# A change to a kernel

A Trainium2 kernel in raw Bass for eight cores. Each change is traced through the code before it is run; then its result is given, and at the end why.

## The inputs

From the reference program:

~~~python
D_MODEL = 1024
BATCH = 2
SEQ = 8192
DEPTH = 1
PLE_DIM = 256
D_MIX = D_MODEL
RET_HEADS = 4
RET_HEAD_DIM = 128
RET_WIDTH = RET_HEADS * RET_HEAD_DIM
RET_CHUNK = 128
MLA_HEADS = 8
MLA_NOPE_DIM = 64
MLA_ROPE_DIM = 32
MLA_QK_DIM = MLA_NOPE_DIM + MLA_ROPE_DIM
MLA_V_DIM = 64
MLA_Q_LORA = 384
MLA_KV_LORA = 256
Q_BLOCK = 128
IN_COLS = 4 * RET_WIDTH + MLA_Q_LORA + MLA_KV_LORA + MLA_ROPE_DIM
D_FF = ((8 * D_MODEL // 3 + 255) // 256) * 256
ROPE_BASE = 10000.0
EPS = 1e-6
def setup_inputs(seed: int = 0) -> dict:
    key = jax.random.key(seed)
    ks = jax.random.split(key, 24)
    L = DEPTH
    def nrm(k, shape, fan_in):
        return jax.random.normal(k, shape, jnp.float32) * (fan_in ** -0.5)
    def gain(k, shape):
        return 1.0 + 0.05 * jax.random.normal(k, shape, jnp.float32)
    return {
        "x": jax.random.normal(ks[0], (BATCH, SEQ, D_MODEL), jnp.float32),
        "p": jax.random.normal(ks[1], (DEPTH, BATCH, SEQ, PLE_DIM), jnp.float32),
        "positions": jnp.broadcast_to(jnp.arange(SEQ, dtype=jnp.int32)[None], (BATCH, SEQ)),
        "pre_mix_norm": gain(ks[2], (L, D_MODEL)),
        "w_in": nrm(ks[3], (L, D_MODEL, IN_COLS), D_MODEL),
        "ret_gn_w": gain(ks[4], (L, RET_WIDTH)),
        "mla_q_norm": gain(ks[5], (L, MLA_Q_LORA)),
        "w_uq": nrm(ks[6], (L, MLA_Q_LORA, MLA_HEADS * MLA_QK_DIM), MLA_Q_LORA),
        "mla_kv_norm": gain(ks[7], (L, MLA_KV_LORA)),
        "w_ukv": nrm(ks[8], (L, MLA_KV_LORA, MLA_HEADS * (MLA_NOPE_DIM + MLA_V_DIM)), MLA_KV_LORA),
        "w_o": nrm(ks[9], (L, D_MIX, D_MODEL), D_MIX),
        "post_mix_norm": gain(ks[10], (L, D_MODEL)),
        "pre_ffn_norm": gain(ks[11], (L, D_MODEL)),
        "w_gate": nrm(ks[12], (L, D_MODEL, D_FF), D_MODEL),
        "w_up": nrm(ks[13], (L, D_MODEL, D_FF), D_MODEL),
        "w_down": nrm(ks[14], (L, D_FF, D_MODEL), D_FF),
        "post_ffn_norm": gain(ks[15], (L, D_MODEL)),
        "w_ple_proj": nrm(ks[16], (L, PLE_DIM, D_MODEL), PLE_DIM),
        "ple_norm": gain(ks[17], (L, D_MODEL)),
        "w_ple_gate": nrm(ks[18], (L, D_MODEL, D_MODEL), D_MODEL),
        "b_ple_gate": 0.02 * jax.random.normal(ks[19], (L, D_MODEL), jnp.float32),
    }
~~~

## The kernel

This version passes the check below. Parts that the changes do not touch are left out, as marked.

~~~python
import contextlib
import math
import numpy as np
import concourse.bass as bass
import concourse.mybir as mybir
from concourse.bass_utils import run_bass_kernel_spmd
F32 = mybir.dt.float32
BF16 = mybir.dt.bfloat16
I32 = mybir.dt.int32
AF = mybir.ActivationFunctionType
ALU = mybir.AluOpType
D = 1024
S = 8192
NBLK = 64
NG = 8
NCH = 16
NOWN = 16
INC = 2720
# ... lines 19 to 25 left out
class Arena:
# ... lines 27 to 29 left out
        self.top = 0
    def f32(self, cols):
        off = self.top
        self.top += cols
        assert self.top <= self.n, ("arena overflow", self.top, self.n)
        return self.t[:, off:off + cols]
    def bf(self, cols):
        return self.f32((cols + 1) // 2).bitcast(BF16)[:, 0:cols]
# ... lines 38 to 40 left out
    def __init__(self, e, sem, start=0):
        self.e = e
        self.sem = sem
# ... lines 44 to 49 left out
def build_program():
    nc = bass.Bass("TRN2", target_bir_lowering=False)
    def din(name, shape, dt=F32):
        return nc.dram_tensor(name, shape, dt, kind="ExternalInput").ap()
    x_all = din("x_all", [S, D])
    x_turned = din("x_turned", [NCH, 128, 8, 512])
    p_own = din("p_own", [NOWN * 128, 256])
    pos_all = din("pos_all", [128, NBLK], I32)
    chunk_end = din("chunk_end", [128, 8])
# ... lines 59 to 65 stand in the diff
    w_uq = din("w_uq", [384, 768])
    mla_kv_norm = din("mla_kv_norm", [256])
    w_ukv = din("w_ukv", [256, 1024])
    w_o = din("w_o", [D, D])
    post_mix_norm = din("post_mix_norm", [D])
    pre_ffn_norm = din("pre_ffn_norm", [D])
    w_gate = din("w_gate", [D, DFF])
    w_up = din("w_up", [D, DFF])
    w_down = din("w_down", [DFF, D])
# ... lines 75 to 84 left out
    def sem(name):
        return es.enter_context(nc.semaphore(name))
    A = Arena(es.enter_context(nc.sbuf_tensor("arena", [128, ACOLS], F32))[:, :], ACOLS)
    PS = es.enter_context(nc.psum_tensor("ps", [128, 4096], F32))[:, :]
    banks = [PS[:, i * 512:(i + 1) * 512] for i in range(8)]
    pairs = [PS[:, i * 1024:(i + 1) * 1024] for i in range(4)]
# ... lines 91 to 93 left out
    ident = A.bf(128)
# ... lines 95 to 110 left out
    cqnT = A.bf(3 * 2048)
    KT_A = A.bf(S)
    retT = A.bf(4 * 2048)
    m_ph12 = A.top
    m_attw = m_ph12 + 8192
    ck3 = ckvnT.rearrange("p (k t) -> p k t", k=2)
    cq3 = cqnT.rearrange("p (k t) -> p k t", k=3)
    rt3 = retT.rearrange("p (k t) -> p k t", k=4)
    w_in_sb = A.bf(8 * INC)
    w_in3 = w_in_sb.rearrange("p (k n) -> p k n", k=8)
    pmn = A.f32(8)
    XT = [A.bf(4096).rearrange("p (k t) -> p k t", k=8) for _ in range(2)]
    XS = [A.f32(1024) for _ in range(2)]
# ... lines 124 to 160 left out
    geps = [A.f32(4) for _ in range(2)]
# ... lines 162 to 164 left out
    Rsel = A.bf(512)
    ckvn = [A.bf(1024) for _ in range(2)]
    krs = [A.f32(128) for _ in range(2)]
    kr1 = A.f32(128)
    kr2 = A.f32(128)
# ... lines 170 to 176 stand in the diff
    che3 = che.rearrange("p (a s) -> p a s", a=2)
# ... lines 178 to 184 stand in the diff
    g_trig, a_trig, a_sx, v_st, a_sd, v_xr = sem("g_trig"), sem("a_trig"), sem("a_sx"), sem("v_st"), sem("a_sd"), sem("v_xr")
    p_rk, p_rv, p_ck, p_rq, p_rg, p_cq = sem("p_rk"), sem("p_rv"), sem("p_ck"), sem("p_rq"), sem("p_rg"), sem("p_cq")
    v_rk, v_ve, a_vm, v_ck, v_rq, v_cqn, v_pt = (sem("v_rk"), sem("v_ve"), sem("a_vm"), sem("v_ck"), sem("v_rq"),
                                                 sem("v_cqn"), sem("v_pt"))
    a_rc, a_rcq, a_sg, a_tc, a_tk, a_qk, a_gn, a_cq, a_ro = (sem("a_rc"), sem("a_rcq"), sem("a_sg"), sem("a_tc"), sem("a_tk"),
                                                             sem("a_qk"), sem("a_gn"), sem("a_cq"), sem("a_ro"))
    g_kb, g_qb, g_kr, g_T, g_ro, v_R = sem("g_kb"), sem("g_qb"), sem("g_kr"), sem("g_T"), sem("g_ro"), sem("v_R")
# ... lines 192 to 225 stand in the diff
        e.wait_ge(g_const, 1)
        def proj(n, c0, ncols, bank):
            xt = XT[(n // 4) % 2]
            t = slice((n % 4) * 128, (n % 4 + 1) * 128)
            for kc in range(8):
                ins = e.matmul(bank[:, 0:ncols], lhsT=xt[:, kc, t], rhs=w_in3[:, kc, c0:c0 + ncols], start=(kc == 0), stop=(kc == 7))
            return ins
        def project(n):
            c, s = n // 4, n % 4
            if s == 0:
                e.wait_ge(d_xT[c % 2], 16 * (c // 2 + 1))
            if s == 0:
                k0 = 0
                if c >= 1:
                    e.wait_ge(v_pt, c)
            elif s == 1:
                k0 = 6
                e.wait_ge(v_ck, 4 * c + 1)
            elif s == 2:
                k0 = 9
                e.wait_ge(v_cqn, c + 1)
            else:
                k0 = 13
                e.wait_ge(v_rk, 4 * c + 3)
            proj(n, 512, 512, banks[k0 % 4]).then_inc(p_rk, 1)
            if s == 0:
                if c >= 1:
                    e.wait_ge(v_rk, 4 * c)
            elif s == 1:
                e.wait_ge(v_rq, c + 1)
            elif s == 2:
                e.wait_ge(v_rk, 4 * c + 2)
            else:
                e.wait_ge(v_ve, 4 * c + 3)
            proj(n, 1024, 512, banks[(k0 + 1) % 4]).then_inc(p_rv, 1)
            if s == 0:
                if c >= 1:
                    e.wait_ge(v_ve, 4 * c)
            elif s == 1:
                e.wait_ge(a_sg, c + 1)
            elif s == 2:
                e.wait_ge(v_ve, 4 * c + 2)
            else:
                e.wait_ge(v_ck, 4 * c + 3)
            proj(n, 2432, 288, banks[(k0 + 2) % 4]).then_inc(p_ck, 1)
            if s == 0:
                if c >= 1:
                    e.wait_ge(v_ck, 4 * c)
                proj(n, 0, 512, banks[3]).then_inc(p_rq, 1)
                e.wait_ge(v_rk, 4 * c + 1)
                proj(n, 1536, 512, banks[0]).then_inc(p_rg, 1)
                e.wait_ge(v_ve, 4 * c + 1)
                proj(n, 2048, 384, banks[1]).then_inc(p_cq, 1)
        def update(n):
            c, s = n // 4, n % 4
            e.wait_ge(g_kb, n + 1)
            e.wait_ge(v_ve, n + 1)
# ... lines 283 to 287 left out
            if s >= 1:
                e.wait_ge(a_vm, 3 * c + s)
# ... lines 290 to 334 left out
        def turn_cq(c):
# ... lines 336 to 338 left out
            for k in range(3):
                ins = e.transpose(out=t6[:, k * 128:(k + 1) * 128], in_=cqn[:, k * 128:(k + 1) * 128], identity=ident)
            ins.then_inc(p_tcq, 1)
        def turn_out(c):
            t6 = banks[6].bitcast(BF16)
            e.wait_ge(a_cq, min(c + 2, NCH))
            e.wait_ge(g_ro, c + 1)
# ... lines 346 to 356 stand in the diff
                turn_latent(c - 1)
            if s == 1:
                if c >= 1:
# ... lines 360 to 369 left out
        e.wait_ge(g_pad, 1)
        e.wait_ge(a_pad, 4)
        for ib in range(NOWN):
            ins = e.transpose(out=banks[ib // 4][:, (ib % 4) * 128:(ib % 4 + 1) * 128], in_=pad[:, ib, :], identity=identf)
            if ib % 4 == 3:
                ins.then_inc(p_pad, 1)
        e.wait_ge(a_tc, NCH)
        turn_out(NCH - 1)
    def act_stage1(e):
        ca.e = e
        e.wait_ge(d_misc, 64)
# ... lines 381 to 385 left out
        def squares(n):
            e.wait_ge(d_x[n % 2], 16 * (n // 2 + 1))
            e.activation(out=XS[n % 2], in_=XS[n % 2], func=AF.Square, accum_out=xss[:, n:n + 1]).then_inc(a_sx, 1)
        def tables(c):
            t = CS[c % 2]
            e.wait_ge(g_trig, c + 1)
            if c >= 2:
                e.wait_ge(v_rk, 4 * c - 4)
                e.wait_ge(v_rq, c - 1)
                e.wait_ge(g_kr, c - 1)
            e.activation(out=t[:, 0:320], in_=TD, func=AF.Sin, scale=-2 * PI)
            e.activation(out=t[:, 320:640], in_=TC_, func=AF.Sin, scale=-2 * PI).then_inc(a_trig, 1)
# ... lines 398 to 412 stand in the diff
            ca.settle()
            bank = banks[(2, 8, 11, 15)[s] % 4]
            ca.mark(e.activation(out=junk[:, 0:256], in_=bank[:, 0:256], func=AF.Square, accum_out=css[:, n:n + 1]))
            ca.settle()
            e.activation(out=csd[:, n:n + 1], in_=css[:, n:n + 1], func=AF.Sqrt, bias=xep[:, n:n + 1], scale=1.0 / 256).then_inc(a_rc, 1)
            if s >= 1:
                e.wait_ge(v_ve, n + 1)
                if s == 3:
                    e.wait_ge(p_u, n - 1)
                e.activation(out=VM[s % 2], in_=VE[s], func=AF.Copy, scale=bef[:, (c % 2) * 4 + s:(c % 2) * 4 + s + 1]).then_inc(a_vm, 1)
# ... lines 423 to 425 left out
            if s == 0:
                e.wait_ge(p_cq, c + 1)
                ca.mark(e.activation(out=junk[:, 0:384], in_=banks[1][:, 0:384], func=AF.Square, accum_out=qst[:, 3 * c:3 * c + 1]))
                ca.settle()
                e.activation(out=qst[:, 3 * c + 1:3 * c + 2], in_=qst[:, 3 * c:3 * c + 1], func=AF.Sqrt, bias=xep[:, n:n + 1], scale=1.0 / 384).then_inc(a_rcq, 1)
# ... lines 431 to 433 left out
                e.activation(out=SGT[c % 2], in_=banks[0], func=AF.Silu, scale=xr[:, n:n + 1]).then_inc(a_sg, 1)
                if c + 1 < NCH:
                    tables(c + 1)
                if c >= 1:
                    e.wait_ge(p_tc, c)
                    e.copy(out=ck3[:, :, (c - 1) * 512:c * 512], in_=banks[6].bitcast(BF16).rearrange("p (k t) -> p k t", k=2)).then_inc(a_tc, 1)
                    e.wait_ge(p_tk, c)
                    e.copy(out=KT_A[64:128, (c - 1) * 512:c * 512], in_=banks[7].bitcast(BF16)[64:128, 0:512]).then_inc(a_tk, 1)
# ... lines 442 to 446 left out
            if s == 2:
                e.wait_ge(p_tcq, c + 1)
                e.copy(out=cq3[:, :, c * 128:(c + 1) * 128], in_=banks[6].bitcast(BF16)[:, 0:384].rearrange("p (k t) -> p k t", k=3)).then_inc(a_cq, 1)
# ... lines 450 to 456 left out
        e.copy(out=ck3[:, :, (c - 1) * 512:c * 512], in_=banks[6].bitcast(BF16).rearrange("p (k t) -> p k t", k=2)).then_inc(a_tc, 1)
        e.wait_ge(p_tk, c)
        e.copy(out=KT_A[64:128, (c - 1) * 512:c * 512], in_=banks[7].bitcast(BF16)[64:128, 0:512]).then_inc(a_tk, 1)
        e.wait_ge(p_ck, NB)
        e.wait_ge(p_cq, NCH)
        e.wait_ge(g_kr, NCH)
        for lo, src, f in ((64, Cq3, SM_SCALE), (80, Cq3, SM_SCALE), (96, Sq3, -SM_SCALE), (112, Sq3, SM_SCALE)):
            e.activation(out=pad[:, :, lo:lo + 16], in_=src, func=AF.Copy, scale=f).then_inc(a_pad, 1)
# ... lines 465 to 468 left out
    def dve_stage1(e):
        cv.e = e
        e.wait_ge(d_pos, 16)
        e.wait_ge(d_misc, 64)
        e.tensor_copy(out=pos_f, in_=pos_i).then_inc(v_pos, 1)
        e.tensor_scalar(out=inv80, in0=inv80, scalar1=1.0 / (2 * PI), scalar2=None, op0=ALU.mult).then_inc(v_pos, 1)
        e.wait_ge(a_const, 1)
        e.tensor_scalar(out=dk, in0=dk, scalar1=128.0 ** -0.5, scalar2=None, op0=ALU.mult)
        e.tensor_scalar(out=gg, in0=gg, scalar1=EPS, scalar2=None, op0=ALU.mult).then_inc(v_const, 1)
        def row_stats(c):
            q = slice(4 * c, 4 * c + 4)
            a = c % 2
            e.wait_ge(a_sx, 4 * c + 4)
            e.wait_ge(v_const, 1)
            if c >= 2:
                e.wait_ge(v_ve, 4 * c - 4)
# ... lines 485 to 491 left out
            e.tensor_tensor(out=dkr[a].rearrange("p (s h) -> p s h", s=4), in0=dk4[:, a, :, :], in1=xr2[:, q].unsqueeze(2).to_broadcast([128, 4, 4]),
                            op=ALU.mult).then_inc(v_st, 1)
        def row_scale(c):
            q = slice(4 * c, 4 * c + 4)
            e.wait_ge(a_sd, c + 1)
# ... lines 497 to 518 left out
        def group_norm(c):
# ... lines 520 to 524 left out
            for h in range(4):
                ins = e.tensor_scalar(out=yn[:, h * 128:(h + 1) * 128], in0=banks[7][:, h * 128:(h + 1) * 128],
                                      scalar1=gnst[:, 24 + 2 * h:25 + 2 * h], scalar2=gnst[:, 40 + h:41 + h], op0=ALU.subtract, op1=ALU.mult)
            ins.then_inc(v_yn, 1)
        def carry_on(c):
            e.wait_ge(p_u, 4 * c + 4)
            e.wait_ge(g_T, c + 1)
            if c >= 1:
                e.wait_ge(p_y, c)
# ... lines 534 to 541 stand in the diff
            c, s = n // 4, n % 4
            t = CS[c % 2]
            rk, rv, ck = [banks[((0, 6, 9, 13)[s] + i) % 4] for i in range(3)]
            e.wait_ge(a_trig, c + 1)
            e.wait_ge(p_rk, n + 1)
            if n >= 2:
                e.wait_ge(g_kb, n - 1)
            rope_products(rk, t, s, KT1[n % 2], KT2[n % 2]).then_inc(v_rk, 1)
            e.wait_ge(p_rv, n + 1)
# ... lines 551 to 555 left out
            e.tensor_tensor(out=ve_of(n).rearrange("p (h d) -> p h d", h=4), in0=rv.rearrange("p (h d) -> p h d", h=4),
                            in1=dkr[c % 2][:, s * 4:s * 4 + 4].unsqueeze(2).to_broadcast([128, 4, 128]), op=ALU.mult).then_inc(v_ve, 1)
# ... lines 558 to 567 left out
            e.tensor_scalar(out=krs[c % 2][:, s * 32:(s + 1) * 32], in0=ck[:, 256:288], scalar1=xr[:, n:n + 1], scalar2=None, op0=ALU.mult).then_inc(v_ck, 1)
            if s == 0:
                e.wait_ge(p_rq, c + 1)
                if c >= 1:
                    e.wait_ge(g_qb, c)
                e.wait_ge(g_trig, min(c + 2, NCH))
                rope_products(banks[3], t, 0, QT1, QT2).then_inc(v_rq, 1)
# ... lines 575 to 579 left out
                e.tensor_scalar(out=cqn, in0=banks[1][:, 0:384], scalar1=qst[:, 3 * c + 2:3 * c + 3], scalar2=None, op0=ALU.mult).then_inc(v_cqn, 1)
                if c >= 1:
                    carry_on(c - 1)
            if s == 2:
# ... lines 584 to 590 left out
                e.tensor_tensor(out=PT.rearrange("p (h c) -> p h c", h=4), in0=banks[0].rearrange("p (h c) -> p h c", h=4),
                                in1=cmask.unsqueeze(1).to_broadcast([128, 4, 128]), op=ALU.mult).then_inc(v_pt, 1)
            if s == 3 and c + 1 < NCH:
                row_scale(c + 1)
        carry_on(NCH - 1)
        group_stats(NCH - 1)
        group_norm(NCH - 1)
        for b in range(4):
# ... lines 599 to 604 stand in the diff
        for kc in range(3):
            cv.mark(e.tensor_scalar(out=wq4[:, kc, :, 0:96], in0=wq4[:, kc, :, 0:96], scalar1=qn[:, kc:kc + 1], scalar2=None, op0=ALU.mult))
        cv.settle()
        for kc in range(3):
            e.tensor_copy(out=wq4[:, kc, :, 96:112], in_=wq4[:, kc, :, 80:96])
# ... lines 610 to 617 stand in the diff
            cg.mark(e.memset(gam[:, h * 128:(h + 1) * 128], math.exp(512 * RET_LOGG[h])))
        cg.mark(e.memset(krst, 0.0))
# ... lines 620 to 624 left out
        e.tensor_copy(out=ident, in_=identf).then_inc(g_const, 1)
# ... lines 626 to 628 left out
        def turns(c):
            if c >= 1:
                e.wait_ge(a_trig, c)
# ... lines 632 to 649 left out
            e.tensor_tensor(out=TD, in0=TD, in1=TB, op=ALU.subtract).then_inc(g_trig, 1)
        def rope_key(c):
# ... lines 652 to 669 left out
            e.tensor_tensor(out=k5[:, :, :, 0, :], in0=a4[:, :, 0, :].unsqueeze(2).to_broadcast([128, 4, 2, 16]),
                            in1=b4[:, :, 0, :].unsqueeze(2).to_broadcast([128, 4, 2, 16]), op=ALU.subtract)
            e.tensor_tensor(out=k5[:, :, :, 1, :], in0=a4[:, :, 1, :].unsqueeze(2).to_broadcast([128, 4, 2, 16]),
                            in1=b4[:, :, 1, :].unsqueeze(2).to_broadcast([128, 4, 2, 16]), op=ALU.add).then_inc(g_kr, 1)
        def gated(c):
            e.wait_ge(v_yn, c + 1)
            e.wait_ge(a_sg, c + 1)
            if c >= 1:
# ... lines 678 to 683 stand in the diff
            if s == 0 and c >= 1:
                rope_key(c - 1)
            e.wait_ge(v_rk, n + 1)
# ... lines 687 to 691 left out
            if s == 0:
                if c >= 1 and c + 1 < NCH:
                    e.wait_ge(p_ck, 4 * c)
                    e.dma_start(out=XT[(c + 1) % 2], in_=x_turned[c + 1]).then_inc(d_xT[(c + 1) % 2], 16)
                e.wait_ge(v_rq, c + 1)
# ... lines 697 to 699 left out
            if s == 1:
                if c >= 1:
                    e.wait_ge(v_R, c)
                e.tensor_tensor(out=Tt, in0=Rst, in1=gam, op=ALU.mult).then_inc(g_T, 1)
# ... lines 704 to 707 left out
        rope_key(NCH - 1)
        e.wait_ge(p_ck, NB)
        e.wait_ge(p_cq, NCH)
        e.memset(pad[:, :, 0:64], SM_SCALE).then_inc(g_pad, 1)
        for k in range(2):
            for t in range(2):
                e.dma_start(out=wkv4[:, k, t, :].rearrange("p (h d) -> p h d", h=8),
                            in_=w_ukv[k * 128:(k + 1) * 128, :].rearrange("p (h t d) -> p h t d", h=8, t=2)[:, :, t, :]).then_inc(d_aw, 16)
# ... lines 716 to 721 stand in the diff
        stage1.tensor(pe_stage1)
        stage1.scalar(act_stage1)
        stage1.vector(dve_stage1)
        stage1.gpsimd(pool_stage1)
    A.top = m_ph12
    mlaT = A.bf(4 * 2048)
    mla3 = mlaT.rearrange("p (k t) -> p k t", k=4)
    w_o_sb = A.bf(8 * 1024)
    w_o3 = w_o_sb.rearrange("p (k n) -> p k n", k=8)
# ... lines 731 to 747 stand in the diff
    E4 = m_E
    assert m_E6 - m_E >= 7 * 1408
    wg3 = A.t[:, m_carry:m_carry + 11264].bitcast(BF16).rearrange("p (k n) -> p k n", k=8)
    wu3 = A.t[:, E4:E4 + 11264].bitcast(BF16).rearrange("p (k n) -> p k n", k=8)
    w_o_src = w_o.rearrange("(k p) n -> p k n", p=128)
# ... lines 753 to 759 stand in the diff
        for g in range(NG):
            for kc in range(2 * g + 2):
                steps.append((h, g, kc))
    NT = len(steps)
# ... lines 764 to 836 stand in the diff
    def sp_stage2(e):
# ... lines 838 to 844 stand in the diff
        e.wait_ge(p_pv, 6 * PER)
        for k in range(0, 8, 4):
            e.dma_start(out=w_o3[:, k:k + 4, :], in_=w_o_src[:, k:k + 4, :]).then_inc(d_wo, 16)
        e.wait_ge(p_it, KV_MADE)
# ... lines 849 to 851 left out
        e.wait_ge(d_pf, 32)
# ... lines 853 to 855 left out
        e.wait_ge(v_it, MADE)
# ... lines 857 to 860 left out
        e.wait_ge(p_pv, 7 * PER)
        for k in range(4, 7):
            e.dma_start(out=wu3[:, k, :], in_=wu_src[:, k, :]).then_inc(d_wu, 16)
    def pe_stage2(e):
        seen = [0]
        def made(w):
# ... lines 867 to 940 stand in the diff
            e.wait_ge(p_it, w + 1)
            p4 = bank_of(w).rearrange("p (j a d) -> p j a d", j=4, a=2)
            e.copy(out=VS[0][:, 4 * i:4 * i + 4, 0:64], in_=p4[:, :, 0, :])
# ... lines 944 to 954 stand in the diff
            kind, h, i = items[w]
            e.wait_ge(p_it, w + 1)
            ps = bank_of(w)
            c = slice(i * 512, (i + 1) * 512)
            if kind == "k":
                e.tensor_copy(out=KTS[(2 * h) % 3][0:64, c], in_=ps[0:64, :])
                e.tensor_copy(out=KTS[(2 * h + 1) % 3][0:64, c], in_=ps[64:128, :]).then_inc(v_it, 1)
            elif kind == "v":
                p4 = ps.rearrange("p (j a d) -> p j a d", j=4, a=2)
                e.tensor_copy(out=VS[(2 * h) % 3][:, 4 * i:4 * i + 4, 0:64], in_=p4[:, :, 0, :])
                e.tensor_copy(out=VS[(2 * h + 1) % 3][:, 4 * i:4 * i + 4, 0:64], in_=p4[:, :, 1, :]).then_inc(v_it, 1)
            elif kind == "o":
# ... lines 967 to 978 stand in the diff
            e.tensor_tensor(out=OS[:, 2 * g:2 * g + 2, 64 * a:64 * a + 64], in0=acc3[:, :, 0:64], in1=rd.unsqueeze(2).to_broadcast([128, 2, 64]),
                            op=ALU.mult).then_inc(v_on, 1)
# ... lines 981 to 992 stand in the diff
        stage2.tensor(pe_stage2)
        stage2.scalar(act_stage2)
        stage2.vector(dve_stage2)
        stage2.gpsimd(pool_stage2)
    def at_f32(off, cols):
        assert off + cols <= ACOLS, ("arena overflow", off + cols)
# ... lines 999 to 1027 left out
    def sp_mix(e):
        e.dma_start(out=bc_post, in_=post_mix_norm.partition_broadcast(128)).then_inc(d_m3, 16)
        def rows(i):
# ... lines 1031 to 1033 left out
            e.dma_start(out=HX[i % NHX], in_=x_all[i * 512:i * 512 + 128, :]).then_inc(d_x3[i % NHX], 16)
# ... lines 1035 to 1075 left out
    def act_mix(e):
        ca.e = e
        def stat_h(j):
# ... lines 1079 to 1082 left out
            e.activation(out=st_h(j)[:, 2:3], in_=st_h(j)[:, 0:1], func=AF.Sqrt, bias=epsc, scale=1.0 / 1024).then_inc(a_rh, 1)
        def norm_h(j):
# ... lines 1085 to 1087 left out
            e.activation(out=HN[j % 2], in_=HX[j % NHX], func=AF.Copy, scale=st_h(j)[:, 3:4]).then_inc(a_hn, 1)
        for i in range(NOWN):
# ... lines 1090 to 1095 left out
            e.activation(out=st_m(i)[:, 2:3], in_=st_m(i)[:, 0:1], func=AF.Sqrt, bias=epsc, scale=1.0 / 1024).then_inc(a_rm, 1)
# ... lines 1097 to 1103 left out
    def dve_mix(e):
        cv.e = e
        e.wait_ge(d_m3, 16)
        e.wait_ge(d_pf, 32)
# ... lines 1108 to 1110 left out
        def turned(j):
# ... lines 1112 to 1114 left out
            e.tensor_tensor(out=HT[j % 2].rearrange("p (k t) -> p k t", k=8), in0=banks[4 + j % 2].bitcast(BF16).rearrange("p (k t) -> p k t", k=8),
                            in1=pfn.unsqueeze(2).to_broadcast([128, 8, 128]), op=ALU.mult).then_inc(v_hT, 1)
        for i in range(NOWN):
# ... lines 1118 to 1122 left out
            e.scalar_tensor_tensor(out=TM[i % 2], in0=pairs[i % 2], scalar=st_m(i)[:, 3:4], in1=bc_post, op0=ALU.mult, op1=ALU.mult).then_inc(v_mx, 1)
# ... lines 1124 to 1220 left out
    def pe_stage4(e):
# ... lines 1222 to 1280 left out
        for i in range(NOWN):
# ... lines 1282 to 1286 left out
            for half in range(2):
                c = slice(half * 512, (half + 1) * 512)
                ps = banks[2 * (i % 2) + half]
# ... lines 1290 to 1295 left out
    def act_stage4(e):
# ... lines 1297 to 1299 left out
        for q in range(4):
# ... lines 1301 to 1306 left out
            for b in range(4):
# ... lines 1308 to 1312 left out
                e.activation(out=st_d(n)[:, 2:3], in_=st_d(n)[:, 0:1], func=AF.Sqrt, bias=epsc, scale=1.0 / 1024).then_inc(a_rd, 1)
# ... lines 1314 to 1316 left out
                e.activation(out=st_e(n)[:, 2:3], in_=st_e(n)[:, 0:1], func=AF.Sqrt, bias=epsc, scale=1.0 / 1024).then_inc(a_re, 1)
# ... lines 1318 to 1329 left out
        for i in range(NOWN):
# ... lines 1331 to 1337 left out
            e.activation(out=GG[i % 2], in_=pairs[i % 2], func=AF.Sigmoid).then_inc(a_sg2, 1)
    def dve_stage4(e):
# ... lines 1340 to 1343 left out
        for q in range(4):
            if q >= 1:
                e.wait_ge(p_dn, 4 * q)
            for fc in range(NFC):
# ... lines 1348 to 1352 left out
                e.tensor_tensor(out=actT[:, fc, :], in0=SGM[n % 2], in1=banks[2 * (fc % 2) + 1], op=ALU.mult).then_inc(v_act, 1)
# ... lines 1354 to 1359 left out
            for b in range(4):
# ... lines 1361 to 1366 left out
                e.scalar_tensor_tensor(out=tmp4, in0=pairs[2 + b % 2], scalar=st_d(n)[:, 3:4], in1=bc_pf, op0=ALU.mult, op1=ALU.mult).then_inc(v_dn, 1)
# ... lines 1368 to 1372 left out
                e.scalar_tensor_tensor(out=enb if n < 12 else EN[n], in0=pairs[b % 2], scalar=st_e(n)[:, 3:4], in1=bc_ple, op0=ALU.mult, op1=ALU.mult).then_inc(v_en, 1)
# ... lines 1374 to 1380 left out
        for i in range(NOWN):
# ... lines 1382 to 1388 left out
            e.tensor_tensor(out=GG[i % 2], in0=GG[i % 2], in1=EN[i], op=ALU.mult).then_inc(v_g, 1)
# ... lines 1390 to 1433 left out
def _key_blocks(j):
    order = []
    for t, own in enumerate(_own_blocks(j)):
        order += [own] + [b for b in range(4 * t, 4 * t + 4) if b != own]
    return order
def core_rows(c):
    return c // 4, _own_blocks(c % 4)
def kernel(**inputs):
    x = np.ascontiguousarray(np.asarray(inputs["x"], dtype=np.float32))
    p = np.ascontiguousarray(np.asarray(inputs["p"], dtype=np.float32))[0]
    positions = np.asarray(inputs["positions"]).astype(np.int32)
# ... lines 1445 to 1450 stand in the diff
    in_maps = []
    owns = []
    for c in range(8):
        b, j = c // 4, c % 4
        blks = _own_blocks(j)
        owns.append((b, blks))
        rows = np.concatenate([np.arange(k * 128, (k + 1) * 128) for k in blks])
        keys = _key_blocks(j)
        xp = np.ascontiguousarray(x[b].reshape(NBLK, 128, D)[keys])
# ... lines 1460 to 1473 left out
        am = np.zeros((128, 8, 128), np.float32)
# ... lines 1475 to 1490 left out
        for k, blk in enumerate(blks):
            out[b, blk * 128:(blk + 1) * 128, :] = o[k * 128:(k + 1) * 128, :]
    return out
~~~

## The check

Each version is built for the chip and then run in the instruction-level simulator with its race detector on. The run must end, and the outputs must be finite and agree with the reference within bounds. A version can fail by a data race, a semaphore race, a deadlock, NaN or inf, wrong values, a read of memory that it has not written, or a refusal by the build. The simulator fills memory that was never written with NaN and refuses most reads of bytes that still belong to an earlier tile.

## Change 1, to the kernel above

~~~diff
--- before.py
+++ after.py
@@ -59,7 +59,7 @@
     before = din("before", [128, 8])
     amask = din("amask", [128, 8 * 128])
     rope_inv = din("rope_inv", [128, 80])
-    pre_mix_norm = din("pre_mix_norm", [D])
+    pre_mix_norm = din("pre_mix_norm", [128, 8])
     w_in = din("w_in", [D, INC])
     ret_gn_w = din("ret_gn_w", [512])
     mla_q_norm = din("mla_q_norm", [384])
@@ -170,7 +170,8 @@
     krst = A.bf(4 * 128)
     cqn = A.bf(384)
     ckv_f32 = ckvnT.bitcast(F32)
-    stg0 = [ckv_f32[:, i * INC:(i + 1) * INC] for i in range(3)]
+    NST0 = 6
+    stg0 = [ckv_f32[:, i * INC:(i + 1) * INC] for i in range(3)] + [t.bitcast(F32)[:, 0:INC] for t in (cqnT, KT_A, retT)]
     w_in_src = w_in.rearrange("(k p) n -> p k n", p=128)
     dk4 = dk.rearrange("p (a s h) -> p a s h", a=2, s=4)
     gg3 = gg.rearrange("p (a h) -> p a h", a=2)
@@ -178,7 +179,7 @@
     krst3 = krst.rearrange("p (s d) -> p s d", s=4)
     NB = NBLK
     d_misc, d_pos = sem("d_misc"), sem("d_pos")
-    d_w0 = [sem("d_w0_%d" % i) for i in range(3)]
+    d_w0 = [sem("d_w0_%d" % i) for i in range(NST0)]
     d_xT = [sem("d_xT%d" % i) for i in range(2)]
     d_x = [sem("d_x%d" % i) for i in range(2)]
     g_const, a_const, v_const, a_w, v_w, v_pos = sem("g_const"), sem("a_const"), sem("v_const"), sem("a_w"), sem("v_w"), sem("v_pos")
@@ -192,34 +193,39 @@
     p_u, p_tc, p_tk, p_y, p_tq, p_s, p_tcq, p_tro = (sem("p_u"), sem("p_tc"), sem("p_tk"), sem("p_y"), sem("p_tq"), sem("p_s"),
                                                      sem("p_tcq"), sem("p_tro"))
     v_gn, v_yn = sem("v_gn"), sem("v_yn")
-    d_aw, d_an, d_pf, g_pad, a_pad, p_pad = sem("d_aw"), sem("d_an"), sem("d_pf"), sem("g_pad"), sem("a_pad"), sem("p_pad")
+    d_am, d_aw, d_an, d_pf, g_pad, a_pad, p_pad = sem("d_am"), sem("d_aw"), sem("d_an"), sem("d_pf"), sem("g_pad"), sem("a_pad"), sem("p_pad")
     w_ukv_sb = A.t[:, m_attw:m_attw + 1024].bitcast(BF16)
     w_ukv3 = w_ukv_sb.rearrange("p (k n) -> p k n", k=2)
     wkv4 = w_ukv_sb.rearrange("p (k t n) -> p k t n", k=2, t=2)
     w_uq_sb = A.t[:, m_attw + 1024:m_attw + 2560].bitcast(BF16)
     wq4 = w_uq_sb.rearrange("p (k h d) -> p k h d", k=3, h=8)
     cs = A.t[:, m_attw + 2560:m_attw + 4608]
+    m_am = m_attw + 4608 + 3 * 2624 + 4096 + 2048
+    am = A.t[:, m_am:m_am + 512].bitcast(BF16)
     pad = A.t[:, m_ph12:m_ph12 + 2048].rearrange("p (b c) -> p b c", b=NOWN)
     def ve_of(n):
         return VE0[(n // 4) % 2] if n % 4 == 0 else VE[n % 4]
     def sp_stage1(e):
         e.dma_start(out=inv80, in_=rope_inv).then_inc(d_misc, 16)
-        e.dma_start(out=pmn, in_=pre_mix_norm.rearrange("(k p) -> p k", p=128), allow_slow_non_contiguous=True).then_inc(d_misc, 16)
+        e.dma_start(out=pmn, in_=pre_mix_norm).then_inc(d_misc, 16)
         e.dma_start(out=che, in_=chunk_end).then_inc(d_misc, 16)
         e.dma_start(out=bef, in_=before).then_inc(d_misc, 16)
         e.dma_start(out=pos_i, in_=pos_all).then_inc(d_pos, 16)
         for k in range(8):
-            if k >= 3:
-                j = k - 3
+            if k >= NST0:
+                j = k - NST0
                 e.wait_ge(a_w if j % 2 == 0 else v_w, j // 2 + 1)
-            e.dma_start(out=stg0[k % 3], in_=w_in_src[:, k, :]).then_inc(d_w0[k % 3], 16)
-            if k < 2:
-                e.dma_start(out=XS[k], in_=x_all[k * 128:(k + 1) * 128, :]).then_inc(d_x[k], 16)
+            e.dma_start(out=stg0[k % NST0], in_=w_in_src[:, k, :]).then_inc(d_w0[k % NST0], 16)
+            if k in (2, 5):
+                for n in (0, 1) if k == 2 else (2, 3):
+                    if n >= 2:
+                        e.wait_ge(a_sx, n - 1)
+                    e.dma_start(out=XS[n % 2], in_=x_all[n * 128:(n + 1) * 128, :]).then_inc(d_x[n % 2], 16)
         e.dma_start(out=kvn, in_=mla_kv_norm.rearrange("(k p) -> p k", p=128), allow_slow_non_contiguous=True).then_inc(d_an, 16)
         e.dma_start(out=qn, in_=mla_q_norm.rearrange("(k p) -> p k", p=128), allow_slow_non_contiguous=True).then_inc(d_an, 16)
         e.dma_start(out=gnw, in_=ret_gn_w.rearrange("(k p) -> p k", p=128), allow_slow_non_contiguous=True).then_inc(d_pf, 16)
         e.dma_start(out=pfn, in_=pre_ffn_norm.rearrange("(k p) -> p k", p=128), allow_slow_non_contiguous=True).then_inc(d_pf, 16)
-        for n in range(2, NB):
+        for n in range(4, NB):
             e.wait_ge(a_sx, n - 1)
             e.dma_start(out=XS[n % 2], in_=x_all[n * 128:(n + 1) * 128, :]).then_inc(d_x[n % 2], 16)
     def pe_stage1(e):
@@ -346,11 +352,21 @@
             for h in range(4):
                 ins = e.transpose(out=t6[:, h * 128:(h + 1) * 128], in_=ro[:, h * 128:(h + 1) * 128], identity=ident)
             ins.then_inc(p_tro, 1)
-        e.wait_ge(a_w, 4)
-        e.wait_ge(v_w, 4)
+        e.wait_ge(d_xT[0], 16)
+        for kc in range(8):
+            e.wait_ge(a_w if kc % 2 == 0 else v_w, kc // 2 + 1)
+            for b, (c0, ncols) in enumerate(((512, 512), (1024, 512), (2432, 288), (0, 512))):
+                ins = e.matmul(banks[b][:, 0:ncols], lhsT=XT[0][:, kc, 0:128], rhs=w_in3[:, kc, c0:c0 + ncols], start=(kc == 0), stop=(kc == 7))
+                if kc == 7:
+                    ins.then_inc((p_rk, p_rv, p_ck, p_rq)[b], 1)
+        e.wait_ge(v_rk, 1)
+        proj(0, 1536, 512, banks[0]).then_inc(p_rg, 1)
+        e.wait_ge(v_ve, 1)
+        proj(0, 2048, 384, banks[1]).then_inc(p_cq, 1)
         for n in range(NB):
             c, s = n // 4, n % 4
-            project(n)
+            if n >= 1:
+                project(n)
             if n >= 1:
                 update(n - 1)
             if s == 0 and c >= 1:
@@ -398,15 +414,18 @@
         def deviation(c):
             e.wait_ge(v_st, c + 1)
             e.activation(out=xsd[:, 4 * c:4 * c + 4], in_=xv[:, 4 * c:4 * c + 4], func=AF.Sqrt).then_inc(a_sd, 1)
-        for n in range(2):
+        tables(0)
+        for k in range(0, 8, 2):
+            if k == 4:
+                squares(0)
+                squares(1)
+            e.wait_ge(d_w0[k % NST0], 16 * (k // NST0 + 1))
+            e.activation(out=w_in3[:, k, :], in_=stg0[k % NST0], func=AF.Copy, scale=pmn[:, k:k + 1]).then_inc(a_w, 1)
+        for n in range(2, 4):
             squares(n)
-        for k in range(0, 8, 2):
-            e.wait_ge(d_w0[k % 3], 16 * (k // 3 + 1))
-            e.activation(out=w_in3[:, k, :], in_=stg0[k % 3], func=AF.Copy, scale=pmn[:, k:k + 1]).then_inc(a_w, 1)
-        for n in range(2, 6):
+        deviation(0)
+        for n in range(4, 6):
             squares(n)
-        tables(0)
-        deviation(0)
         for n in range(NB):
             c, s = n // 4, n % 4
             e.wait_ge(p_ck, n + 1)
@@ -534,8 +553,8 @@
             e.tensor_tensor(out=Rsel, in0=Tt, in1=banks[5], op=ALU.add)
             e.tensor_tensor(out=Rst, in0=Tt, in1=banks[4], op=ALU.add).then_inc(v_R, 1)
         for k in range(1, 8, 2):
-            e.wait_ge(d_w0[k % 3], 16 * (k // 3 + 1))
-            e.tensor_scalar(out=w_in3[:, k, :], in0=stg0[k % 3], scalar1=pmn[:, k:k + 1], scalar2=None, op0=ALU.mult).then_inc(v_w, 1)
+            e.wait_ge(d_w0[k % NST0], 16 * (k // NST0 + 1))
+            e.tensor_scalar(out=w_in3[:, k, :], in0=stg0[k % NST0], scalar1=pmn[:, k:k + 1], scalar2=None, op0=ALU.mult).then_inc(v_w, 1)
         row_stats(0)
         row_scale(0)
         for n in range(NB):
@@ -599,6 +618,7 @@
             e.wait_ge(p_pad, b + 1)
             e.tensor_copy(out=cs[:, b * 512:(b + 1) * 512], in_=banks[b])
         e.wait_ge(d_an, 32)
+        e.wait_ge(d_am, 16)
         e.wait_ge(d_aw, 16 * 7)
         for kc in range(2):
             e.tensor_scalar(out=w_ukv3[:, kc, :], in0=w_ukv3[:, kc, :], scalar1=kvn[:, kc:kc + 1], scalar2=None, op0=ALU.mult)
@@ -610,8 +630,7 @@
             e.tensor_copy(out=wq4[:, kc, :, 112:128], in_=wq4[:, kc, :, 64:80])
     def pool_stage1(e):
         cg.e = e
-        for c in range(2):
-            e.dma_start(out=XT[c], in_=x_turned[c]).then_inc(d_xT[c], 16)
+        e.dma_start(out=XT[0], in_=x_turned[0]).then_inc(d_xT[0], 16)
         cg.mark(e.memset(ones_t, 1.0))
         cg.mark(e.memset(epsc, EPS))
         for h in range(4):
@@ -678,6 +697,8 @@
                 e.wait_ge(p_tro, c)
             e.tensor_tensor(out=ro, in0=yn, in1=SGT[c % 2], op=ALU.mult).then_inc(g_ro, 1)
         turns(0)
+        e.wait_ge(v_w, 3)
+        e.dma_start(out=XT[1], in_=x_turned[1]).then_inc(d_xT[1], 16)
         turns(1)
         for n in range(NB):
             c, s = n // 4, n % 4
@@ -716,6 +737,11 @@
         for k in range(3):
             e.dma_start(out=wq4[:, k, :, 0:96],
                         in_=w_uq[k * 128:(k + 1) * 128, :].rearrange("p (h d) -> p h d", h=8)).then_inc(d_aw, 16)
+        e.wait_ge(v_rq, NCH)
+        e.wait_ge(a_trig, NCH)
+        e.wait_ge(a_vm, 3 * NCH)
+        e.wait_ge(a_sd, NCH)
+        e.dma_start(out=am, in_=amask).then_inc(d_am, 16)
         gated(NCH - 1)
     with nc.Block() as stage1:
         stage1.sync(sp_stage1)
@@ -731,17 +757,18 @@
     m_E = A.top
     assert m_E == m_attw
     A.f32(4608)
-    V_2 = A.bf(NBLK * 96)
-    V_0 = A.bf(NBLK * 96)
+    V_2 = A.bf(NBLK * 82)
+    V_0 = A.bf(NBLK * 82)
     m_E6 = A.top
-    V_1 = A.bf(NBLK * 96)
+    V_1 = A.bf(NBLK * 82)
     VS = [v.rearrange("p (b d) -> p b d", b=NBLK) for v in (V_0, V_1, V_2)]
     KT_B = A.bf(S)
     QT = A.bf(2 * 2048)
     QT3 = QT.rearrange("p (a t) -> p a t", a=2)
-    am = A.bf(8 * 128)
+    assert A.top == m_am
+    A.f32(512)
     am3 = am.rearrange("p (i q) -> p i q", i=8)
-    PTS = [A.bf(1024) for _ in range(3)]
+    PTS = [A.bf(1024) for _ in range(4)]
     OS = A.bf(NOWN * 128).rearrange("p (b d) -> p b d", b=NOWN)
     rden = A.f32(4)
     KTS = [KT_A, KT_B, w_o_sb]
@@ -753,7 +780,7 @@
     wg_src = w_gate.rearrange("(k p) n -> p k n", p=128)
     wu_src = w_up.rearrange("(k p) n -> p k n", p=128)
     d_wo, d_wg, d_wu, g_wo = sem("d_wo"), sem("d_wg"), sem("d_wu"), sem("g_wo")
-    d_am, d_kr, g_ones, v_am, a_it = sem("d_am"), [sem("d_kr%d" % i) for i in range(2)], sem("g_ones"), sem("v_am"), sem("a_it")
+    d_kr, g_ones, a_it, v_mk = [sem("d_kr%d" % i) for i in range(2)], sem("g_ones"), sem("a_it"), sem("v_mk")
     p_it, v_it, p_sc, a_exp, p_pv, v_on = sem("p_it"), sem("v_it"), sem("p_sc"), sem("a_exp"), sem("p_pv"), sem("v_on")
     steps = []
     for h in range(8):
@@ -764,73 +791,60 @@
     PER = NT // 8
     def first_step(h, g):
         return PER * h + g * (g + 1)
-    UNITS = {"k": 2, "v": 4, "q": 3, "o": 1}
-    COST = {"k": 216, "v": 116, "q": 216, "o": 130}
     def width(t):
         h, g, kc = steps[t]
         return 128 if kc == 2 * g + 1 else 256
+    def diagonal(t):
+        h, g, kc = steps[t]
+        return kc >= 2 * g
     def needed_at(it):
         kind, h, i = it
         if kind == "q":
-            return max(0, first_step(h, 2 * i) - 2)
-        g = i // 2
-        t = first_step(2 * h, g) + i
-        return max(0, t - 2) if kind == "k" else t
+            return first_step(h, 2 * i) - 3
+        t = first_step(2 * h, i // 2) + i
+        return t - 3 if kind == "k" else t + 1
     order = []
     for hp in range(4):
-        mine = []
+        start = 0 if hp == 0 else PER * (2 * hp - 1)
         for c in range(16):
             if c % 4 == 0:
-                mine.append(("q", 2 * hp, c // 4))
-            mine += [("k", hp, c), ("v", hp, c)]
-        start = 0 if hp == 0 else PER * (2 * hp - 1) - 1
-        order += [(needed_at(it), start, it) for it in mine]
+                order.append((needed_at(("q", 2 * hp, c // 4)), start, ("q", 2 * hp, c // 4)))
+            order += [(needed_at((kind, hp, c)), start, (kind, hp, c)) for kind in "kv"]
         order += [(needed_at(("q", 2 * hp + 1, c)), PER * 2 * hp, ("q", 2 * hp + 1, c)) for c in range(4)]
         for g in range(NG):
-            t = first_step(2 * hp + 1, g + 1) + 1
-            order.append((t + 20, min(t, NT - 1), ("o", hp, g)))
-    order.sort(key=lambda o: (min(o[0], NT + 40), o[1]))
-    PRO = 5
-    items = [o[2] for o in order[:PRO]]
-    assert sorted(items) == sorted([("q", 0, 0), ("k", 0, 0), ("v", 0, 0), ("k", 0, 1), ("v", 0, 1)])
-    waiting = order[PRO:]
-    units_at = [[] for _ in range(NT)]
-    spare = 0.0
-    half_done = None
-    for t in range(NT):
-        n2 = width(min(t + 2, NT - 1))
-        h2, g2, kc2 = steps[min(t + 2, NT - 1)]
-        pe = 4 * (n2 * 0.43 + (57 if kc2 >= 2 * g2 else 0)) + (232 if width(t) == 256 else 116)
-        spare = min(max(spare, -100.0), 150.0) + 0.9 * ((915 if width(t) == 256 else 490) - pe)
-        while True:
-            if half_done is None:
-                ready_now = [o for o in waiting if o[1] <= t]
-                if not ready_now:
-                    break
-                o = ready_now[0]
-                if spare <= 0 and o[0] > t + 4 and not (t == NT - 1):
-                    break
-                waiting.remove(o)
-                items.append(o[2])
-                half_done = [o, 0]
-            o, u = half_done
-            if u > 0 and spare <= 0 and o[0] > t + 4 and t < NT - 1:
+            t = first_step(2 * hp + 1, g + 1) + 2
+            order.append((t + 24, t, ("o", hp, g)))
+    order.sort(key=lambda o: (o[0], o[1]))
+    items = [("q", 0, 0), ("k", 0, 0), ("v", 0, 0), ("k", 0, 1), ("v", 0, 1)]
+    PRO = len(items)
+    waiting = [o for o in order if o[2] not in items]
+    items_at = [[] for _ in range(NT + 4)]
+    since = 9
+    for t in range(NT + 4):
+        since += 1
+        for _ in range(2):
+            able = [o for o in waiting if o[1] <= t]
+            if not able:
                 break
-            units_at[t].append((len(items) - 1, u))
-            spare -= COST[o[2][0]]
-            half_done = [o, u + 1] if u + 1 < UNITS[o[2][0]] else None
-    assert not waiting and half_done is None
+            need, start, it = able[0]
+            busy = t < NT and (diagonal(t) or (t + 1 < NT and diagonal(t + 1)))
+            pace = 2 if it[0] == "o" or need < t + 14 or it[1] in (3, 6, 7) else 3
+            if need <= t + 2 or t >= NT or (since >= pace and not busy):
+                waiting.remove(able[0])
+                items_at[t].append(len(items))
+                items.append(it)
+                since = 0
+            else:
+                break
+    assert not waiting
     NIT = len(items)
-    place = {it: w + 1 for w, it in enumerate(items)}
     by_act = [w for w in range(PRO) if items[w][0] == "v"]
     count = [w + 1 - len([x for x in by_act if x <= w]) for w in range(NIT)]
-    place = {it: count[w - 1] for it, w in place.items()}
+    place = {it: count[w] for w, it in enumerate(items)}
     MADE = max(w for it, w in place.items() if it[0] != "o")
     KV_MADE = max(w for w, it in enumerate(items) if it[0] in "kv") + 1
     def bank_of(w):
-        return banks[w] if w < 4 else banks[6 + w % 2]
-    def finished_at(t):
-        return [w for w, u in units_at[t] if u + 1 == UNITS[items[w][0]]]
+        return banks[w] if w < PRO else banks[7]
     def last(t):
         h, g, kc = steps[t]
         return kc == 2 * g + 1
@@ -838,7 +852,6 @@
         for i in range(2):
             e.dma_start(out=KTS[i + 1][64:128, :], in_=KT_A[64:128, :]).then_inc(d_kr[i], 16)
     def pool_stage2(e):
-        e.dma_start(out=am, in_=amask).then_inc(d_am, 16)
         for v in VS:
             ins = e.memset(v[:, :, 64:65], 1.0)
         ins.then_inc(g_ones, 1)
@@ -867,74 +880,74 @@
             if w > seen[0]:
                 e.wait_ge(v_it, w)
                 seen[0] = w
-        def unit(w, u):
+        def item(w):
             kind, h, i = items[w]
-            if u == 0:
-                if w >= 6:
-                    made(count[w - 2])
-                if kind == "o":
-                    e.wait_ge(v_on, 8 * (2 * h + 1) + i + 1)
+            if w > PRO:
+                made(count[w - 1])
+            if kind == "o":
+                e.wait_ge(v_on, 8 * (2 * h + 1) + i + 1)
             ps = bank_of(w)
             if kind == "k":
-                ins = e.matmul(ps, lhsT=wkv4[:, u, 0, 128 * h:128 * h + 128], rhs=ck3[:, u, i * 512:(i + 1) * 512], start=(u == 0), stop=(u == 1))
+                for kc in range(2):
+                    ins = e.matmul(ps, lhsT=wkv4[:, kc, 0, 128 * h:128 * h + 128], rhs=ck3[:, kc, i * 512:(i + 1) * 512], start=(kc == 0), stop=(kc == 1))
             elif kind == "v":
-                t = slice((4 * i + u) * 128, (4 * i + u + 1) * 128)
-                for kc in range(2):
-                    ins = e.matmul(ps[:, u * 128:(u + 1) * 128], lhsT=ck3[:, kc, t], rhs=wkv4[:, kc, 1, 128 * h:128 * h + 128], start=(kc == 0), stop=(kc == 1))
+                for j in range(4):
+                    t = slice((4 * i + j) * 128, (4 * i + j + 1) * 128)
+                    for kc in range(2):
+                        ins = e.matmul(ps[:, j * 128:(j + 1) * 128], lhsT=ck3[:, kc, t], rhs=wkv4[:, kc, 1, 128 * h:128 * h + 128], start=(kc == 0), stop=(kc == 1))
             elif kind == "o":
                 for b in range(2):
                     ins = e.transpose(out=ps.bitcast(BF16)[:, b * 128:(b + 1) * 128], in_=OS[:, 2 * i + b, :], identity=ident)
             else:
-                ins = e.matmul(ps, lhsT=wq4[:, u, h, :], rhs=cq3[:, u, i * 512:(i + 1) * 512], start=(u == 0), stop=(u == 2))
-            if u + 1 == UNITS[kind]:
-                ins.then_inc(p_it, 1)
+                for kc in range(3):
+                    ins = e.matmul(ps, lhsT=wq4[:, kc, h, :], rhs=cq3[:, kc, i * 512:(i + 1) * 512], start=(kc == 0), stop=(kc == 2))
+            ins.then_inc(p_it, 1)
         def scores(t):
             h, g, kc = steps[t]
-            if t >= 2:
-                e.wait_ge(a_exp, t - 1)
             made(place[("q", h, g // 2)])
             made(place[("k", h // 2, kc)])
             if t in (PER, 2 * PER):
                 e.wait_ge(d_kr[h - 1], 16)
-            ps = pairs[t % 2]
+            if t >= 3:
+                e.wait_ge(a_exp, t - 2)
+            ps = pairs[t % 3]
             n = width(t)
             q = slice((g + 1) * 256 - n, (g + 1) * 256)
             for j in range(4):
                 blk = 4 * kc + j
-                c0 = j * n
-                ins = e.matmul(ps[:, c0:c0 + n], lhsT=KTS[h % 3][:, blk * 128:(blk + 1) * 128], rhs=QT3[:, h % 2, q], start=True, stop=(kc < 2 * g))
-                if kc >= 2 * g:
-                    ins = e.matmul(ps[:, c0:c0 + 128], lhsT=ident, rhs=am3[:, blk - 8 * g, :], start=False, stop=True)
+                ins = e.matmul(ps[:, j * n:(j + 1) * n], lhsT=KTS[h % 3][:, blk * 128:(blk + 1) * 128], rhs=QT3[:, h % 2, q], start=True, stop=True)
             ins.then_inc(p_sc, 1)
         def values(t):
             h, g, kc = steps[t]
             r = 8 * h + g
-            if kc == 0 and r >= 2:
-                e.wait_ge(v_on, r - 1)
+            if kc == 0 and r >= 1:
+                e.wait_ge(v_on, r)
             if ("v", h // 2, kc) not in [items[w] for w in by_act]:
                 made(place[("v", h // 2, kc)])
-            e.wait_ge(a_exp, t + 1)
+            if t + 4 >= NT:
+                e.wait_ge(a_exp, t + 1)
+            if diagonal(t):
+                e.wait_ge(v_mk, 2 * r + kc - 2 * g + 1)
             n = width(t)
-            acc = banks[4 + r % 2]
             for j in range(4):
                 for b in range(2 - n // 128, 2):
-                    ins = e.matmul(acc[:, b * 128:b * 128 + 65], lhsT=PTS[t % 3][:, j * n + b * 128 + n - 256:j * n + b * 128 + n - 128],
+                    ins = e.matmul(banks[6][:, b * 128:b * 128 + 65], lhsT=PTS[t % 4][:, j * n + b * 128 + n - 256:j * n + b * 128 + n - 128],
                                    rhs=VS[h % 3][:, 4 * kc + j, 0:65], start=(kc == 0 and j == 0 and b == 0), stop=(last(t) and j == 3))
             ins.then_inc(p_pv, 1)
         for w in range(PRO):
-            for u in range(UNITS[items[w][0]]):
-                unit(w, u)
-        e.wait_ge(v_am, 1)
+            item(w)
         e.wait_ge(g_ones, 1)
         scores(0)
         e.wait_ge(a_it, len(by_act))
         scores(1)
-        for t in range(NT):
-            if t + 2 < NT:
-                scores(t + 2)
-            values(t)
-            for w, u in units_at[t]:
-                unit(w, u)
+        scores(2)
+        for t in range(NT + 4):
+            if t + 3 < NT:
+                scores(t + 3)
+            if 1 <= t <= NT:
+                values(t - 1)
+            for w in items_at[t]:
+                item(w)
     def act_stage2(e):
         for w in by_act:
             kind, h, i = items[w]
@@ -944,11 +957,11 @@
             e.copy(out=VS[1][:, 4 * i:4 * i + 4, 0:64], in_=p4[:, :, 1, :]).then_inc(a_it, 1)
         e.activation(out=junk[:, 0:1], in_=epsc, func=AF.Exp)
         for t in range(NT):
+            if t >= 4:
+                e.wait_ge(p_pv, t - 3)
             e.wait_ge(p_sc, t + 1)
-            if t >= 3:
-                e.wait_ge(p_pv, t - 2)
             n = 4 * width(t)
-            e.activation(out=PTS[t % 3][:, 0:n], in_=pairs[t % 2][:, 0:n], func=AF.Exp).then_inc(a_exp, 1)
+            e.activation(out=PTS[t % 4][:, 0:n], in_=pairs[t % 3][:, 0:n], func=AF.Exp).then_inc(a_exp, 1)
     def dve_stage2(e):
         cv.e = e
         def item(w):
@@ -967,12 +980,18 @@
                 e.tensor_copy(out=mla3[:, h, i * 256:(i + 1) * 256], in_=ps.bitcast(BF16)[:, 0:256]).then_inc(v_it, 1)
             else:
                 e.tensor_tensor(out=QT3[:, h % 2, c], in0=ps, in1=cs[:, c], op=ALU.mult).then_inc(v_it, 1)
+        def mask(t):
+            h, g, kc = steps[t]
+            e.wait_ge(a_exp, t + 1)
+            n = width(t)
+            p3 = PTS[t % 4][:, 0:4 * n].rearrange("p (j q) -> p j q", j=4)[:, :, 0:128]
+            e.tensor_tensor(out=p3, in0=p3, in1=am3[:, 4 * (kc - 2 * g):4 * (kc - 2 * g) + 4, :], op=ALU.mult).then_inc(v_mk, 1)
         def normalise(t):
             h, g, kc = steps[t]
             r = 8 * h + g
             a = h % 2
             e.wait_ge(p_pv, t + 1)
-            acc3 = banks[4 + r % 2][:, 0:256].rearrange("p (b d) -> p b d", b=2)
+            acc3 = banks[6][:, 0:256].rearrange("p (b d) -> p b d", b=2)
             rd = rden[:, 2 * (r % 2):2 * (r % 2) + 2]
             cv.mark(e.reciprocal(out=rd.unsqueeze(2), in_=acc3[:, :, 64:65]))
             cv.settle()
@@ -981,12 +1000,12 @@
         for w in range(PRO):
             if w not in by_act:
                 item(w)
-        e.wait_ge(d_am, 16)
-        e.tensor_scalar(out=am, in0=am, scalar1=1.0, scalar2=30000.0, op0=ALU.subtract, op1=ALU.mult).then_inc(v_am, 1)
-        for t in range(NT):
-            if last(t):
-                normalise(t)
-            for w in finished_at(t):
+        for t in range(NT + 4):
+            if t < NT and diagonal(t):
+                mask(t)
+            if 1 <= t <= NT and last(t - 1):
+                normalise(t - 1)
+            for w in items_at[t]:
                 item(w)
     with nc.Block() as stage2:
         stage2.sync(sp_stage2)
@@ -1445,6 +1464,7 @@
     wnames = ["pre_mix_norm", "w_in", "ret_gn_w", "mla_q_norm", "w_uq", "mla_kv_norm", "w_ukv", "w_o", "post_mix_norm",
               "pre_ffn_norm", "w_gate", "w_up", "w_down", "post_ffn_norm", "w_ple_proj", "ple_norm", "w_ple_gate", "b_ple_gate"]
     W = {n: np.ascontiguousarray(np.asarray(inputs[n], dtype=np.float32)[0]) for n in wnames}
+    W["pre_mix_norm"] = np.ascontiguousarray(W["pre_mix_norm"].reshape(8, 128).T)
     if "nc" not in _NC_CACHE:
         _NC_CACHE["nc"] = build_program()
     nc = _NC_CACHE["nc"]
~~~

### Trace

1. The hunks, in order.
- Inputs: `pre_mix_norm` becomes `[128, 8]`, turned on the host.
- Staging: `stg0` grows to six buffers (adds cqnT, KT_A, retT), with six `d_w0`.
- Names: `d_am` moves to stage 1; `am` is placed at `m_am`.
- SP: weight and XS loads are reordered.
- PE: block 0's projections run kc-outer over banks 0 to 3.
- Act: `tables(0)`, weights, squares and `deviation(0)` are reordered.
- DVE: the modulus changes, and a `d_am` wait is added.
- Pool: XT[1] is delayed; the am DMA goes before `gated(NCH - 1)`.
- Stage 2: V pitch 82, four PTS, scores in pairs 0 to 2, accumulator in bank 6, items in bank 7, mask as a multiply on DVE with `v_mk`, new item schedule.

2. Host and staging. `reshape(8, 128).T` gives [p, k] = w[128k+p], as the old rearrange did. The stages need 2720 fp32 columns; cqnT has 3072, KT_A and retT 4096, and ckvnT's 8192 hold 3*2720 = 8160. The first later writes there are Act's copies behind PE transposes, and PE has waited up to `a_w` 4 and `v_w` 4.

3. SP against Act: is there a cycle? SP issues k=0..2, XS 0 and 1, then k=3..5, then waits `a_sx` 1 and 2. Act runs `tables(0)`, k=0, k=2, squares 0 and 1, then k=4: all are already loaded. k=6 waits `a_w` 1 and k=7 waits `v_w` 1, so stages 0 and 1 are free, and each semaphore's first 16 has been observed before the second DMA. Squares 2 and 3 make `a_sx` 4; `row_stats(0)` then gives `v_st` 1 for `deviation(0)`. SP's `range(4, NB)` continues with `a_sx` 3. No cycle.

4. `tables(0)` needs `g_trig` 1 from Pool's `turns(0)`, which stands before Pool's new `v_w` 3 wait. That wait needs DVE k=5, whose load SP issues before its `a_sx` waits. XT[1] is first read at n=4 behind `d_xT[1]`. Lines 381 to 385 and 632 to 649 are left out.

5. PE block 0. The four groups interleave but sit in four banks; the Trainium skill's PSUM page says a starting matmul clears bits only in its own bank. Increments at kc=7 reach p_rk, p_rv, p_ck and p_rq, then banks 0 and 1 are reused after `v_rk` 1 and `v_ve` 1, as `project(0)` did. `project` is skipped only for n=0, so counts match.

6. The am placement. 4608 + 3*2624 + 4096 + 2048 equals the stage 2 allocations from m_E (64*82/2 = 2624), so `assert A.top == m_am` holds. Relative to m_ph12 the region is 26816 to 27328; w_in, pmn, XT and XS end at 17032, so it lies among later buffers whose lines are left out. Pool waits `v_rq` 16, `a_trig` 16, `a_vm` 48 and `a_sd` 16; all these totals are reached without `gated(15)`. Whether they cover every occupant cannot be seen. The DMA casts fp32 to bf16 and is issued from Pool, which is legal. DVE waits `d_am` 16 and is the only later reader of am.

7. Space. V narrows by 3*448 columns and PTS adds 512, a net fall. m_E6 - m_E = 4608 + 5248 = 9856 = 7*1408, so that assert just holds. wu3 k=4..6 ends at 9856, inside V_2 and V_0, after `p_pv` 7*72; head 7 uses V_1, beyond.

8. Prologue banks. Items q, k, v, k, v use banks 0 to 4; by_act is w=2 and 4. `scores(0)` (banks 0, 1) waits v_it 2; `a_it` 2 frees banks 2 and 4; `scores(1)` waits v_it 3 for bank 3; `scores(2)` uses 4 and 5. Item w=5 is the first in bank 7; later ones wait `made(count[w - 1])`, so DVE has read the previous item.

9. Step pipeline. `scores(t)` for t>=3 waits `a_exp` t-2, meaning exp(t-3) has read pairs[t%3]. exp(t) waits `p_pv` t-3, meaning values(t-4) has read PTS[t%4]. Does `values` lack an exp wait? values(t-1) follows scores(t+3), which waited `a_exp` t+1. At the end t=572 runs scores(575), waiting 573, then values(571); values(572) has 572+4 >= 576 and waits for itself. Covered at both ends.

10. Mask. Row r's steps kc=2g and 2g+1 give v_mk 2r+1 and 2r+2, exactly what `values` waits for. Old masking added (am-1)*30000 on the first 128 query columns of each j; the new one multiplies those columns by am3[4*(kc-2g)+j]. At n=128 the slice is the whole second query block. The operands are bf16 in SBUF at equal start partitions. The masked scores' exponentials stay finite for inputs of this scale.

11. Accumulator in one bank. values at kc=0 waits `v_on` r, after the previous row's normalise. The first kc has width 256, so b=0 starts and clears the bank, and b=1 overwrites. In `scores`, a second start in a bank clears bits only; the finished data stays.

12. Could PE, DVE and Act wait on each other? In DVE iteration t: mask(t) needs exp(t), hence scores(t) (PE iteration t-3) and values(t-4); normalise(t-1) needs values(t-1), which PE issues before its items of t. PE's scores(t+3) must use only items placed by t-1. For k and q, need is step-3 and placement is forced from need-2. Trips: t=0 places k2 (need 1) and k3 (need 2); t=1 places q(0,1) (need 3); scores(4) at iteration 1 finds k2, scores(6) at iteration 3 finds q1. v2 (need 5) goes at t=3 and v3 at t=4, before values(4) at iteration 5.

13. A later head: for head 2 at T=144, the needs are q, k0: 141, k1: 142, v0, k2: 145, v1, k3: 146, q1: 147. Two forced per iteration suffices, even if pacing placed none. Last item: o(3,7) starts at 504+72+2 = 578, within range(580). Row 63's normalise is DVE iteration 576, so `v_on` 64 precedes it.

14. Reuse across heads. hp=1 starts at 72, writing KTS[0] and VS[0]; values(71) is in PE iteration 72 before its items, and `p_it` orders DVE's write. hp=2 starts at 216, hp=3 at 360, likewise after heads 2 and 4. QT's slot 0 is free at the same starts, and slot 1's q items start at 72*2hp. OS rows are transposed about 70 steps before the next pair's write, with forcing after 22.

15. No printed line fails. The riskiest new access is the am DMA into stage 1 memory, closed only as far as `e.wait_ge(a_sd, NCH)` and its three neighbours show; the unprinted layout leaves a possible data race there. In stage 2 the riskiest is the single accumulator, closed by `e.wait_ge(v_on, r)`. The forecast is a pass.

Verdict before the run: it passes the check (chance of passing: 77 in 100).

### Result

The version passed the check. It also gave the right result on a Trainium2 chip.

## Why change 1 passed

A near version failed with a data race:

~~~text
RaceCondition: Single-core race (core 0)
READ(arena) without proper synchronization with prior op WRITE(arena) which is Activation instruction #1027, but this READ is only synchronized with Activation instructions through #1026.
Prior Instruction I-17953 : ACT Activation out=[dt.bfloat16@arena_set+98340:[[106368, 128], [1, 1024]]] in=[dt.float32@ps_set:[[4096, 128], [1, 1024]], 0, 1, 0] func=ActivationFunctionType.Exp  update:S[a_exp]++1
[cut]
~~~

From that version to this one:

~~~diff
--- before.py
+++ after.py
@@ -844,6 +844,4 @@
     MADE = max(w for it, w in place.items() if it[0] != "o")
     KV_MADE = max(w for w, it in enumerate(items) if it[0] in "kv") + 1
-    global DBG
-    DBG=(items_at,items,steps,place,needed_at,KV_MADE,MADE)
     def bank_of(w):
         return banks[w] if w < PRO else banks[7]
@@ -927,4 +925,6 @@
             if ("v", h // 2, kc) not in [items[w] for w in by_act]:
                 made(place[("v", h // 2, kc)])
+            if t + 4 >= NT:
+                e.wait_ge(a_exp, t + 1)
             if diagonal(t):
                 e.wait_ge(v_mk, 2 * r + kc - 2 * g + 1)
@@ -945,8 +945,4 @@
             if t + 3 < NT:
                 scores(t + 3)
-            if t == NT - 1:
-                e.wait_ge(a_exp, NT - 1)
-            if t == NT:
-                e.wait_ge(a_exp, NT)
             if 1 <= t <= NT:
                 values(t - 1)
~~~

The easiest place to break is the tail of stage 2. `values(t - 1)` has no exp wait of its own for most steps. It leans on `scores(t + 3)`, issued just before it on PE, whose `e.wait_ge(a_exp, t - 2)` gives a count of t+1 in loop terms. That cover stops after the last one: with NT = 576, `scores(575)` runs in iteration 572 and waits for 573, enough for `values(571)` and `values(572)`.

The near version added waits only at iterations NT - 1 and NT, for 575 and 576. Iteration 574 issues `values(573)`, which needs 574 and got no wait. Step 573 is head 7, kc 13; only kc 14 and 15 are diagonal there, so `v_mk` does not cover it either.

The message fits: a read ordered through Activation #1026, while #1027, an Exp 1024 columns wide, wrote the bytes. One increment is missing. The pair is exp(573) and the matmuls of `values(573)`. The message does not number the step, but its Exp reads `ps_set` from the first column, which is `pairs[0]`, so the step is a multiple of 3, as 573 is, and no other step of the near version lacks a wait.

This version puts `if t + 4 >= NT: e.wait_ge(a_exp, t + 1)` inside `values`, so steps 572 to 575 each wait for their own exp. The rule, that a cross-engine read needs a wait that covers the write (here, one reaching the exp's increment), comes from the message and from the Trainium skill's account of independent engines.

The trace in hindsight. The forecast was right. Step 9 decided it: it asked whether `values` lacks an exp wait and closed the steady state with the wait in `scores(t + 3)` and the tail with the line that separates this version from the near one. Step 6 rested on left-out lines: which stage 1 buffers lie under `am` is not printed. Step 2 leaned on an unprinted size for ckvnT, and step 10's finite exponentials were an estimate. Step 15 named `e.wait_ge(v_on, r)` as stage 2's riskiest closing line, whereas the near version shows the tail wait was the tighter spot. The result settles the doubt over `am` as far as the simulator's detector sees, and the chip's right result is separate evidence for these inputs.

To carry over. When a software pipeline lets one step's wait cover a later consumer, count the last trips one by one after the covering instruction stops being issued, and check that every remaining consumer has a wait reaching its own producer.
